# Second normalisation in the scheduled block before the feed-forward: high and low halves of the activations pipelined across calls

A Trainium2 kernel in Tile, reviewed for correctness before it was run.

## The reference

~~~python
import math
import jax, jax.numpy as jnp
from jax import lax
import numpy as np
D_MODEL = 1024
BATCH = 1
SEQ = 512
DEPTH = 1
SSD_D_INNER = 1024
SSD_HEAD_DIM = 64
SSD_HEADS = SSD_D_INNER // SSD_HEAD_DIM
SSD_GROUPS = 2
SSD_STATE = 128
SSD_CONV = 4
SSD_CHUNK = 128
SSD_CONV_DIM = SSD_D_INNER + 2 * SSD_GROUPS * SSD_STATE
ATTN_HEAD_DIM = 128
ATTN_HEADS_PER_GROUP = 4
DILATED_GROUPS = ((128, 1), (512, 4), (2048, 16))
ATTN_HEADS = ATTN_HEADS_PER_GROUP * len(DILATED_GROUPS)
ATTN_WIDTH = ATTN_HEADS * ATTN_HEAD_DIM
ATTN_OUT_WIDTH = ATTN_HEADS_PER_GROUP * ATTN_HEAD_DIM
POOL_WINDOWS = (2, 4, 8, 16)
POOL_WIDTH = 1024
POOL_GROUP_WIDTH = POOL_WIDTH // len(POOL_WINDOWS)
N_BRANCHES = 3
D_FF = 4 * D_MODEL
EPS = 1e-6
IN_SIZES = (SSD_D_INNER, SSD_CONV_DIM, SSD_HEADS, ATTN_WIDTH, ATTN_WIDTH, ATTN_WIDTH, POOL_WIDTH, N_BRANCHES * D_MODEL)
IN_WIDTH = SSD_D_INNER + SSD_CONV_DIM + SSD_HEADS + 3 * ATTN_WIDTH + POOL_WIDTH + N_BRANCHES * D_MODEL
kernel_name = "hybrid_ssd_dilattn_pool_gated"
def _rms(x, w):
    xf = x.astype(jnp.float32)
    y = xf * lax.rsqrt(jnp.mean(xf * xf, axis=-1, keepdims=True) + EPS)
    return (y * w.astype(jnp.float32)).astype(x.dtype)
def _alibi_slopes(n):
    def pow2(k):
        start = 2.0 ** (-8.0 / k)
        return [start ** (i + 1) for i in range(k)]
    if math.log2(n).is_integer():
        s = pow2(n)
    else:
        c = 2 ** math.floor(math.log2(n))
        s = pow2(c) + pow2(2 * c)[0::2][: n - c]
    return np.sort(np.asarray(s, np.float32))[::-1].copy()
def _causal_dwconv(x, w, bias):
    ch = x.shape[-1]
    y = lax.conv_general_dilated(x, w[:, None, :].astype(x.dtype), window_strides=(1,),
                                 padding=[(SSD_CONV - 1, 0)],
                                 dimension_numbers=('NWC', 'WIO', 'NWC'),
                                 feature_group_count=ch)
    return y + bias
def _ssd(xs, dt, A, B, C, D):
    b, S, H, P = xs.shape
    G, N, L = SSD_GROUPS, SSD_STATE, SSD_CHUNK
    J = H // G
    nc = S // L
    xc = xs.reshape(b, nc, L, G, J, P)
    X = xc * dt.reshape(b, nc, L, G, J)[..., None]
    a_cum = jnp.cumsum((dt * A).reshape(b, nc, L, G, J), axis=2)
    Bc = B.reshape(b, nc, L, G, N)
    Cc = C.reshape(b, nc, L, G, N)
    seg = a_cum[:, :, :, None] - a_cum[:, :, None, :]
    causal = jnp.tril(jnp.ones((L, L), bool))[:, :, None, None]
    decay = jnp.exp(jnp.where(causal, seg, -jnp.inf))
    cb = jnp.einsum('bclgn,bcsgn->bclsg', Cc, Bc)
    y_diag = jnp.einsum('bclsgj,bcsgjp->bclgjp', cb[..., None] * decay, X)
    Xd = X * jnp.exp(a_cum[:, :, -1:] - a_cum)[..., None]
    states = jnp.einsum('bclgn,bclgjp->bcgjpn', Bc, Xd)
    chunk_decay = jnp.exp(a_cum[:, :, -1])
    def step(h, inp):
        st, dec = inp
        return dec[..., None, None] * h + st, h
    h0 = jnp.zeros((b, G, J, P, N), X.dtype)
    _, prev = lax.scan(step, h0, (jnp.moveaxis(states, 1, 0), jnp.moveaxis(chunk_decay, 1, 0)))
    prev = jnp.moveaxis(prev, 0, 1)
    y_off = jnp.einsum('bclgn,bcgjpn->bclgjp', Cc, prev) * jnp.exp(a_cum)[..., None]
    y = y_diag + y_off + D.reshape(G, J)[:, :, None] * xc
    return y.reshape(b, S, H * P)
def _dilated_window_attn(q, k, v, steps, dilation, slopes):
    b, S, h, e = q.shape
    n = S // dilation
    nb = -(-n // steps)
    n_pad = nb * steps
    def to_sub(t):
        t = t.reshape(b, n, dilation, h, e).transpose(0, 3, 2, 1, 4)
        return jnp.pad(t, ((0, 0), (0, 0), (0, 0), (0, n_pad - n), (0, 0)))
    qs, ks, vs = to_sub(q), to_sub(k), to_sub(v)
    qb = qs.reshape(b, h, dilation, nb, steps, e)
    def band(t):
        tp = jnp.pad(t, ((0, 0), (0, 0), (0, 0), (steps, 0), (0, 0)))
        prev = tp[:, :, :, :n_pad].reshape(b, h, dilation, nb, steps, e)
        cur = t.reshape(b, h, dilation, nb, steps, e)
        return jnp.concatenate([prev, cur], axis=4)
    kb, vb = band(ks), band(vs)
    s = jnp.einsum('bhdnqe,bhdnke->bhdnqk', qb, kb) * (e ** -0.5)
    qi = jnp.arange(steps)[:, None]
    kj = jnp.arange(2 * steps)[None, :]
    rel = qi + steps - kj
    blk = jnp.arange(nb)[:, None, None]
    valid = (rel >= 0) & (rel <= steps) & (blk * steps + kj - steps >= 0)
    alibi = -slopes[:, None, None] * (rel * dilation).astype(jnp.float32)
    s = jnp.where(valid, s + alibi[:, None, None], -jnp.inf)
    lse = jax.nn.logsumexp(s, axis=-1)
    p = jnp.exp(s - lse[..., None])
    o = jnp.einsum('bhdnqk,bhdnke->bhdnqe', p, vb)
    o = o.reshape(b, h, dilation, n_pad, e)[:, :, :, :n].transpose(0, 3, 2, 1, 4).reshape(b, S, h, e)
    lse = lse.reshape(b, h, dilation, n_pad)[:, :, :, :n].transpose(0, 3, 2, 1).reshape(b, S, h)
    return o, lse
def _multi_scale_pool(u, w_mix):
    b, S, _ = u.shape
    ug = u.reshape(b, S, len(POOL_WINDOWS), POOL_GROUP_WIDTH)
    cs = jnp.cumsum(ug, axis=1)
    t = jnp.arange(S)
    outs = []
    for gi, w in enumerate(POOL_WINDOWS):
        csg = cs[:, :, gi]
        shifted = jnp.pad(csg, ((0, 0), (w, 0), (0, 0)))[:, :S]
        count = jnp.minimum(t + 1, w).astype(jnp.float32)[None, :, None]
        outs.append((csg - shifted) / count - ug[:, :, gi])
    pooled = jnp.stack(outs, axis=2)
    return jnp.einsum('bsgi,gio->bsgo', pooled, w_mix).reshape(b, S, POOL_WIDTH)
def _hybrid_mixer(h, w_in, conv_w, conv_b, dt_bias, a_log, d_skip, ssd_norm_w, w_ssd_out,
                  q_norm_w, k_norm_w, w_attn_out, w_pool_mix, pool_scale, w_pool_out, w_out, slopes):
    f32 = jnp.float32
    dtype = h.dtype
    b, S, _ = h.shape
    splits = np.cumsum(IN_SIZES)[:-1].tolist()
    z, xbc, dt_raw, q, k, v, u, gates = jnp.split(h @ w_in, splits, axis=-1)
    xbc = jax.nn.silu(_causal_dwconv(xbc, conv_w, conv_b)).astype(f32)
    xs, Bm, Cm = jnp.split(xbc, [SSD_D_INNER, SSD_D_INNER + SSD_GROUPS * SSD_STATE], axis=-1)
    dt = jax.nn.softplus(dt_raw.astype(f32) + dt_bias.astype(f32))
    A = -jnp.exp(a_log.astype(f32))
    y = _ssd(xs.reshape(b, S, SSD_HEADS, SSD_HEAD_DIM), dt, A,
             Bm.reshape(b, S, SSD_GROUPS, SSD_STATE), Cm.reshape(b, S, SSD_GROUPS, SSD_STATE),
             d_skip.astype(f32))
    y = (y * jax.nn.silu(z.astype(f32))).reshape(b, S, SSD_GROUPS, SSD_D_INNER // SSD_GROUPS)
    y = (y * lax.rsqrt(jnp.mean(y * y, axis=-1, keepdims=True) + EPS)).reshape(b, S, SSD_D_INNER)
    y_ssd = (y * ssd_norm_w.astype(f32)).astype(dtype) @ w_ssd_out
    qh = _rms(q.reshape(b, S, ATTN_HEADS, ATTN_HEAD_DIM).astype(f32), q_norm_w)
    kh = _rms(k.reshape(b, S, ATTN_HEADS, ATTN_HEAD_DIM).astype(f32), k_norm_w)
    vh = v.reshape(b, S, ATTN_HEADS, ATTN_HEAD_DIM).astype(f32)
    outs, lses = [], []
    for gi, (win, dil) in enumerate(DILATED_GROUPS):
        sl = slice(gi * ATTN_HEADS_PER_GROUP, (gi + 1) * ATTN_HEADS_PER_GROUP)
        o, lse = _dilated_window_attn(qh[:, :, sl], kh[:, :, sl], vh[:, :, sl], win // dil, dil, slopes[gi])
        outs.append(o)
        lses.append(lse)
    wts = jax.nn.softmax(jnp.stack(lses, axis=0), axis=0)
    o = jnp.sum(wts[..., None] * jnp.stack(outs, axis=0), axis=0).reshape(b, S, ATTN_OUT_WIDTH)
    y_attn = o.astype(dtype) @ w_attn_out
    y_pool = (_multi_scale_pool(u.astype(f32), w_pool_mix) * pool_scale).astype(dtype) @ w_pool_out
    g_ssd, g_attn, g_pool = jnp.split(jax.nn.sigmoid(gates.astype(f32)).astype(dtype), N_BRANCHES, axis=-1)
    return (g_ssd * y_ssd + g_attn * y_attn + g_pool * y_pool) @ w_out
def setup_inputs(seed: int = 0) -> dict:
    key = jax.random.key(seed)
    ks = jax.random.split(key, 24)
    n = jax.random.normal
    L, D = DEPTH, D_MODEL
    u01 = jax.random.uniform(ks[9], (L, SSD_HEADS))
    dt0 = jnp.exp(u01 * (math.log(0.1) - math.log(0.001)) + math.log(0.001))
    return {
        "x": n(ks[0], (BATCH, SEQ, D), jnp.float32),
        "c": n(ks[1], (BATCH, D), jnp.float32),
        "w_ada": n(ks[2], (L, D, 6 * D)) * D ** -0.5,
        "b_ada": n(ks[3], (L, 6 * D)) * 0.01,
        "norm1_w": 1.0 + 0.05 * n(ks[4], (L, D)),
        "norm2_w": 1.0 + 0.05 * n(ks[5], (L, D)),
        "w_in": n(ks[6], (L, D, IN_WIDTH)) * D ** -0.5,
        "conv_w": n(ks[7], (L, SSD_CONV, SSD_CONV_DIM)) * SSD_CONV ** -0.5,
        "conv_b": n(ks[8], (L, SSD_CONV_DIM)) * 0.01,
        "dt_bias": dt0 + jnp.log(-jnp.expm1(-dt0)),
        "a_log": jnp.log(jax.random.uniform(ks[10], (L, SSD_HEADS), minval=1.0, maxval=16.0)),
        "d_skip": 1.0 + 0.05 * n(ks[11], (L, SSD_HEADS)),
        "ssd_norm_w": 1.0 + 0.05 * n(ks[12], (L, SSD_D_INNER)),
        "w_ssd_out": n(ks[13], (L, SSD_D_INNER, D)) * SSD_D_INNER ** -0.5,
        "q_norm_w": 1.0 + 0.05 * n(ks[14], (L, ATTN_HEAD_DIM)),
        "k_norm_w": 1.0 + 0.05 * n(ks[15], (L, ATTN_HEAD_DIM)),
        "w_attn_out": n(ks[16], (L, ATTN_OUT_WIDTH, D)) * ATTN_OUT_WIDTH ** -0.5,
        "w_pool_mix": n(ks[17], (L, len(POOL_WINDOWS), POOL_GROUP_WIDTH, POOL_GROUP_WIDTH)) * POOL_GROUP_WIDTH ** -0.5,
        "pool_scale": 1.0 + 0.05 * n(ks[18], (L, POOL_WIDTH)),
        "w_pool_out": n(ks[19], (L, POOL_WIDTH, D)) * POOL_WIDTH ** -0.5,
        "w_out": n(ks[20], (L, D, D)) * D ** -0.5,
        "w_ff1": n(ks[21], (L, D, D_FF)) * D ** -0.5,
        "w_ff2": n(ks[22], (L, D_FF, D)) * D_FF ** -0.5,
    }
def reference(x, c, w_ada, b_ada, norm1_w, norm2_w, w_in, conv_w, conv_b, dt_bias, a_log, d_skip,
              ssd_norm_w, w_ssd_out, q_norm_w, k_norm_w, w_attn_out, w_pool_mix, pool_scale,
              w_pool_out, w_out, w_ff1, w_ff2):
    cond = jax.nn.silu(c)
    slopes = jnp.asarray(_alibi_slopes(ATTN_HEADS)).reshape(len(DILATED_GROUPS), ATTN_HEADS_PER_GROUP)
    for l in range(DEPTH):
        mod = (cond @ w_ada[l] + b_ada[l])[:, None, :]
        sh1, sc1, g1, sh2, sc2, g2 = jnp.split(mod, 6, axis=-1)
        h = _rms(x, norm1_w[l]) * (1 + sc1) + sh1
        x = x + g1 * _hybrid_mixer(h, w_in[l], conv_w[l], conv_b[l], dt_bias[l], a_log[l], d_skip[l],
                                   ssd_norm_w[l], w_ssd_out[l], q_norm_w[l], k_norm_w[l], w_attn_out[l],
                                   w_pool_mix[l], pool_scale[l], w_pool_out[l], w_out[l], slopes)
        h = _rms(x, norm2_w[l]) * (1 + sc2) + sh2
        x = x + g2 * (jnp.square(jax.nn.relu(h @ w_ff1[l])) @ w_ff2[l])
    return x
_drawn_inputs = setup_inputs
def setup_inputs(seed=0):
    import zlib
    import numpy as np
    out = dict(_drawn_inputs(seed))
    spreads = {}
    factors = {'b_ada': 3.101,
     'conv_b': 8.0,
     'd_skip': 7.707,
     'ssd_norm_w': 3.972,
     'q_norm_w': 8.0,
     'k_norm_w': 8.0,
     'pool_scale': 3.813}
    for name, (base, spread) in spreads.items():
        noise = np.random.default_rng([zlib.crc32(name.encode()), seed]).standard_normal(out[name].shape)
        drawn = base * np.exp(spread * noise) if base else spread * noise
        out[name] = __import__('jax').numpy.asarray(drawn.astype(out[name].dtype))
    for name, factor in factors.items():
        out[name] = (out[name] * factor).astype(out[name].dtype)
    return out
~~~

## The kernel before

This version passed the check below.

Parts that the change does not touch are left out, as marked.

~~~python
import math
from contextlib import ExitStack
import numpy as np
import concourse.bass as bass
import concourse.tile as tile
from concourse import mybir
from concourse._compat import with_exitstack
F32 = mybir.dt.float32
F32R = mybir.dt.float32r
AF = mybir.ActivationFunctionType
ALU = mybir.AluOpType
PSUM = bass.MemoryType.PSUM
AX = mybir.AxisListType.X
P = 128
D = 1024
T = 512
EPS = 1e-6
MASKED = -1.0e30
WINDOWS = (2, 4, 8, 16)
NBLK = 49
WARM = (7, 2, 8, 5, 7)
AHEAD = 300
SOON = 200
# ... lines 24 to 37 left out
COFF, NCONST = _layout()
def _constants():
# ... lines 40 to 48 left out
    edge = np.ones((4, 16), np.float32)
    for gi, w in enumerate(WINDOWS):
        t = np.arange(w)
        edge[gi, :w] = w / (t + 1.0)
    put("edge", np.tile(edge.reshape(1, -1), (P, 1)))
# ... lines 54 to 72 left out
NVCOLS = _at
Z, XS, BCC, Q, K, VV, U, GS, GA, GP = 0, 2, 4, 5, 8, 11, 14, 16, 18, 20
@with_exitstack
def kernel_body(ctx: ExitStack, tc: tile.TileContext, a: dict, out: bass.AP, dbg=None):
    nc = tc.nc
    cpool = ctx.enter_context(tc.tile_pool(name="cpool", bufs=1))
    sm = ctx.enter_context(tc.tile_pool(name="sm", bufs=1))
    raws = ctx.enter_context(tc.tile_pool(name="raws", bufs=4))
    wsp = ctx.enter_context(tc.tile_pool(name="wsp", bufs=3))
    exp = ctx.enter_context(tc.tile_pool(name="exp", bufs=1))
    gp = ctx.enter_context(tc.tile_pool(name="gp", bufs=1))
    dp = ctx.enter_context(tc.tile_pool(name="dp", bufs=1, space=bass.MemoryType.DRAM))
    pp = ctx.enter_context(tc.tile_pool(name="pp", bufs=1, space=PSUM))
# ... lines 86 to 89 left out
    class Slots:
# ... lines 91 to 93 left out
        def take(self, name, dt):
            i = self.idle.pop(0)
            t = self.pool.tile([P, T], dt, tag=f"{self.prefix}{i}", name=uid(name), bufs=1)
            self.used[id(t)] = (i, t)
            return t
        def free(self, t):
            self.idle.append(self.used.pop(id(t))[0])
    sb, banks = Slots(gp, "b", NBLK), Slots(pp, "p", 8)
    def blk(name, dt=F32):
# ... lines 103 to 108 left out
    def doubles(name, tags=("L0", "L1", "N0", "N1")):
        ts = [exp.tile([P, 2, T], F32R, tag=tag, name=uid(name)) for tag in tags]
        return [t[:, i, :] for t in ts for i in range(2)]
    def small(shape, name, bufs=1, dt=F32):
        return sm.tile(shape, dt, tag=name, name=uid(name), bufs=bufs)
# ... lines 114 to 121 left out
    V, S = nc.vector, nc.scalar
    ncut = COFF["al0"][0]
    cst = cpool.tile([P, ncut + 48], F32, name="cst")
# ... lines 125 to 127 left out
    def table(name):
        at, width = COFF[name]
        t = [blk(name) for _ in range(width // T)]
        for i, x in enumerate(t):
            nc.gpsimd.dma_start(x, a["const"][:, at + i * T : at + (i + 1) * T])
        return t
# ... lines 134 to 162 left out
    def spread(r, nb, name):
        rp = psm(name)
        for b in range(nb):
            dg = small([P, P], "diag", 2)
            V.tensor_scalar(dg, ident, r[:, b : b + 1], None, ALU.mult)
            mm(rp[:, b * P : (b + 1) * P], lhsT=ones, rhs=dg, start=True, stop=True)
        return rp
    def add_square(sums, x):
        if sums is None:
# ... lines 172 to 178 left out
        return sums
    modv = small([P, 4, 8], "modv")
    rows, loaded = [(part, k) for part in (2, 3, 4, 5) for k in range(8)], []
    def ada_piece():
        if len(loaded) == 2 or not rows:
            part, k, wa = loaded.pop(0)
            d = small([P, 2], "dot", 4)
            for i in range(2):
                V.scalar_tensor_tensor(wa[i], wa[i], 1.0, crow[i], ALU.mult, ALU.mult, accum_out=d[:, i : i + 1])
            free(*wa)
            V.scalar_tensor_tensor(modv[:, part - 2, k : k + 1], d[:, 0:1], d[:, 1:2], vc("b_ada", part * 8 + k), ALU.add, ALU.add)
        if rows:
            part, k = rows.pop(0)
            wa = [blk("wa") for _ in range(2)]
            for i in range(2):
# ... lines 194 to 205 left out
    def flush():
        while side:
            side.pop(0)()
    def wsplit(raw, shape):
        wh = wsp.tile(shape, F32R, tag="wh", name=uid("wh"))
        wl = wsp.tile(shape, F32R, tag="wl", name=uid("wl"))
        edges[:] = S.copy(wh, raw), V.tensor_tensor(wl, raw, wh.bitcast(F32), ALU.subtract)
        return wh, wl
    def wstream(w, nk, ch, k0=0, ahead=None):
        for kp in range(nk // 2):
            with tc.high_priority(offset=AHEAD if ahead is None else ahead):
                raw = raws.tile([P, 2, T], F32, tag="raw", name=uid("raw"))
# ... lines 218 to 242 left out
    def split(x, name):
        h, l = blk(name + "h", F32R), blk(name + "l", F32R)
        S.copy(h, x)
        V.tensor_tensor(l, x, h.bitcast(F32), ALU.subtract)
        return h, l
    def evac(ps, name, func=AF.Copy):
# ... lines 249 to 258 left out
    E = mybir.EngineType
    with tc.manual_schedule(engines={E.DVE, E.Activation, E.PE, E.SP}):
# ... lines 261 to 269 left out
        def ada_whole(part, k):
            pool, tag = homes["rrrhlhlrrrhlhlhl"[2 * k + 1 - part]]
            w = pool.tile([P, 2, T], F32, tag=tag, name=uid("wada"))
# ... lines 273 to 302 left out
        def w_low(ch, k):
            wh, wl = wparts[ch, k]
            V.tensor_tensor(wl, wt[ch, k], wh.bitcast(F32), ALU.subtract)
            free(wt[ch, k])
        wps = psm("warm")
# ... lines 308 to 355 left out
        warm(WARM[3])
        rp = psm("rx")
        dg = [small([P, P], f"diag{b}") for b in range(4)]
        for b in range(4):
            if b == 0:
                V.tensor_scalar(dg[b], ident, r[:, b : b + 1], None, ALU.mult)
            else:
                S.mul(dg[b], ident, r[:, b : b + 1])
            mm(rp[:, b * P : (b + 1) * P], lhsT=ones, rhs=dg[b], start=True, stop=True)
        warm(WARM[4])
        w_high(Q, 0)
# ... lines 367 to 370 left out
        hh = [cpool.tile([P, T], F32R, name=f"hh{k}", tag=f"hh{k}") for k in range(8)]
        hl = [cpool.tile([P, T], F32R, name=f"hl{k}", tag=f"hl{k}") for k in range(8)]
        rh = doubles("rh")
        rl = [blk(f"rl{k}", F32R) for k in range(8)]
        us = {}
        def by_residue(part, k):
            return S.copy(toks((rh, rl)[part][k], False), toks((hh, hl)[part][k], True).bitcast(F32))
        def normed(k, R, ts=slice(0, T)):
            if k not in us:
                us[k] = blk("u1")
            V.tensor_tensor(us[k][:, ts], xT[k][:, ts], R[:, ts], ALU.mult)
        def modulate(k, o, ts=slice(0, T)):
            S.activation(o[:, ts], us[k][:, ts], AF.Identity, bias=A1[k][:, 1:2], scale=A1[k][:, 0:1])
        def low(k):
            u = us.pop(k)
            i = V.tensor_tensor(hl[k], u, hh[k].bitcast(F32), ALU.subtract)
            free(u, xT[k])
            return i
        ha, hb = slice(0, T // 2), slice(T // 2, T)
        normed(0, rp, ha)
        for i in range(2):
            V.scalar_tensor_tensor(A1[0][:, i : i + 1], d0[:, i : i + 1], pre[:, 0, i : i + 1], d1[:, i : i + 1], ALU.add, ALU.add)
        modulate(0, hh[0], ha)
        normed(0, rp, hb)
        modulate(0, hh[0], hb)
        S.copy(R1, rp)
        free(rp, wps)
        qkw = small([P, 1], "qkw")
        qps = [acc() for _ in range(4)]
        kps = [acc() for _ in range(4)]
        for k in range(8):
            modulate(k, us[k])
            w_low(Q, k)
            w_low(K, k)
# ... lines 405 to 447 left out
    def take_k(ps):
        ks, rk = take(ps, "k")
        for tb in range(4):
            kv = ks[tb].rearrange("p (h e) -> p h e", h=4)
            with tc.high_priority(offset=SOON):
                V.tensor_tensor(kv, kv, rk[:, tb * 4 : tb * 4 + 4].unsqueeze(2).broadcast_to([P, 4, P]), ALU.mult)
        return ks
    def take_v(ps):
        return evac(ps, "v")
    def prob_ap(pt, gi, b):
# ... lines 458 to 460 left out
        return pt[0][:, b * P : (b + 1) * P]
    def scores(gi, qs, rq, ks):
        mx, zs = small([P, 16], f"mx{gi}"), small([P, 16], f"zs{gi}")
        nmx = small([P, 16], "nmx", 2)
        nkey = 2 * P if gi == 0 else P
        pr, turned, tab = [], {}, []
        def turn(h):
# ... lines 468 to 477 left out
            for tb in range(4):
                nc.tensor.transpose(tp[:, tb * P : (tb + 1) * P], ks[tb][:, hs], ident)
            S.activation(kT, tp, AF.Copy, scale=qkw)
            free(tp)
            if h == 3:
                free(*qs, *ks)
            turned[h] = qT, kT
        def score(h):
            qT, kT = turned.pop(h)
            mxh = mx[:, h * 4 : h * 4 + 4]
            al = tab[h * nkey // T][:, h * nkey % T : h * nkey % T + nkey]
# ... lines 489 to 535 left out
    def weight(mine, other, name):
        M, e, f, t = (small([P, 16], name + x) for x in "Mefz")
        V.tensor_tensor(M, mine[:, 0, :], other[:, 0, :], ALU.max)
        V.tensor_tensor(e, mine[:, 0, :], M, ALU.subtract)
        V.tensor_tensor(f, other[:, 0, :], M, ALU.subtract)
        S.activation(e, e, AF.Exp)
        S.activation(f, f, AF.Exp)
# ... lines 543 to 548 left out
    def joint(stats):
# ... lines 550 to 552 left out
        V.tensor_tensor(m12[:, 0, :], m1, m2, ALU.max)
        V.tensor_tensor(d1, m1, m12[:, 0, :], ALU.subtract)
        V.tensor_tensor(d2, m2, m12[:, 0, :], ALU.subtract)
        S.activation(d1, d1, AF.Exp)
        S.activation(d2, d2, AF.Exp)
# ... lines 558 to 569 left out
    def attn_turn(h, probs, fs):
        res = []
        for gi in range(3):
# ... lines 573 to 576 left out
            pT = [blk("pT") for _ in pt]
            for half in range(len(pt)):
                tp = psm("pT")
                lo = P if (gi == 0 and half == 0) else 0
# ... lines 581 to 586 left out
    def attn_out(h, pTs, vals):
# ... lines 588 to 605 left out
        with tc.high_priority(offset=SOON):
            st["edges"] = S.copy(oh[h], op), V.tensor_tensor(ol[h], op, oh[h].bitcast(F32), ALU.subtract)
        free(op)
    halves = ta, tb = slice(0, T // 2), slice(T // 2, T)
    def input_sums(xh, xl):
        tq = []
        def piece(k):
            def go():
                t1, t2, x, y = (blk("tq") for _ in range(4))
                V.tensor_tensor(t1, xh[k].bitcast(F32), xl[k].bitcast(F32), ALU.add)
                V.tensor_tensor(t2, xh[k + 4].bitcast(F32), xl[k + 4].bitcast(F32), ALU.add)
                V.tensor_tensor(x[:, ta], t1[:, tb], t1[:, ta], ALU.subtract)
                V.tensor_tensor(x[:, tb], t2[:, tb], x[:, ta], ALU.subtract)
                V.tensor_tensor(y[:, ta], t2[:, tb], t1[:, tb], ALU.subtract)
                V.tensor_tensor(y[:, tb], t2[:, ta], x[:, tb], ALU.subtract)
                tq.append((split(x, "tx"), split(y, "ty")))
                free(t1, t2, x, y)
            return go
        return tq, [piece(k) for k in range(4)]
    def seven_products(w, ch, xh, xl, tq, last=False):
        L, N, H = [], [], []
        in_b = lambda row, ts: lambda k: (xh[4 * row + k][:, ts], xl[4 * row + k][:, ts])
        in_t = lambda n: lambda k: tuple(t[:, halves[n % 2]] for t in tq[k][n // 2])
        quarters = lambda t: t.rearrange("p i (n c) -> p (i n) c", n=2)
        lo, hi = ta, tb
        with tc.high_priority(offset=AHEAD):
            for m in range(2):
                L.append(exp.tile([P, 2, T], F32, tag=f"L{m}", name=uid("rawl")))
                H.append(raws.tile([P, 2, T], F32, tag="raw", name=uid("raw")))
                nc.sync.dma_start(L[m], w[ch, m])
                nc.sync.dma_start(H[m], w[ch, 2 + m])
            def parts(srcs):
                wh = wsp.tile([P, 2, T], F32R, tag="wh", name=uid("wh"))
                wl = wsp.tile([P, 2, T], F32R, tag="wl", name=uid("wl"))
                outs = [(wh, wl)] if len(srcs) == 1 else [(quarters(wh)[:, 2 * m : 2 * m + 2, :], quarters(wl)[:, 2 * m : 2 * m + 2, :]) for m in range(2)]
                for x, (h, l) in zip(srcs, outs):
                    S.copy(h, x)
                    V.tensor_tensor(l, x, h.bitcast(F32), ALU.subtract)
                return wh, wl
            a00 = parts([L[m][:, :, lo] for m in range(2)])
            for m in range(2):
                n = exp.tile([P, 2, T], F32, tag=f"N{m}", name=uid("wsum"))
                V.tensor_tensor(n[:, :, lo], L[m][:, :, hi], H[m][:, :, hi], ALU.add)
                V.tensor_tensor(L[m][:, :, hi], L[m][:, :, lo], L[m][:, :, hi], ALU.subtract)
                V.tensor_tensor(n[:, :, hi], n[:, :, lo], L[m][:, :, lo], ALU.subtract)
                V.tensor_tensor(L[m][:, :, lo], H[m][:, :, lo], n[:, :, hi], ALU.subtract)
                N.append(n)
        def pair(p, cols):
# ... lines 654 to 656 left out
        def product(ps, k0, ws, b, first=False):
            for k, (wh, wl) in enumerate(ws, k0):
                bh, bl = b(k)
                for j in range(2):
                    o, cs = ps[:, j * 256 : j * 256 + 256], slice(j * P, (j + 1) * P)
                    for n, (x, y) in enumerate(((wh, bl), (wh, bh), (wl, bh))):
                        mm(o, lhsT=x[:, cs], rhs=y, start=first and k == 0 and j == 0 and n == 0, stop=k == 3 and n == 2, skip_group_check=True)
        def keep(ps):
# ... lines 665 to 674 left out
        X, Z = acc(), acc()
        product(X, 0, quarter(a00), in_b(0, ta), first=True)
        p1 = keep(X)
        for m in range(2):
# ... lines 679 to 692 left out
        Y = acc()
        product(Y, 0, quarter(a01), in_b(1, ta), first=True)
        add(0, ta, Y, p1)
        for m in range(2):
            with tc.high_priority(offset=AHEAD):
# ... lines 698 to 708 left out
        with tc.high_priority(offset=SOON):
            for j in range(2):
                S.copy(rs[2 + j][:, ta], X[:, j * 256 : j * 256 + 256])
        free(X)
        if last:
# ... lines 714 to 745 left out
    def ssd_steps():
# ... lines 747 to 753 left out
        with tc.high_priority(offset=SOON):
            S.copy(wd[:, :, :16], wdt)
            V.tensor_tensor(wd[:, :, 16:], wdt, wd[:, :, :16].bitcast(F32), ALU.subtract)
        yield
        dps = psm("dt")
# ... lines 759 to 801 left out
        S.activation(dec, cps[:, 64:128], AF.Exp, scale=-1.0)
        V.tensor_tensor(dst, pc, cps[:, 64:128], ALU.subtract)
        free(cps)
        S.activation(dst, dst, AF.Exp)
# ... lines 806 to 809 left out
        pt, prow = blk("pcT"), dp.tile([16, T], F32, name="prow")
# ... lines 811 to 823 left out
    def ssd_states(g, xs, BC):
        BT, CT = BC[g], BC[2 + g]
# ... lines 826 to 868 left out
    def ssd_heads(g, j, xs, z):
# ... lines 870 to 877 left out
        for half in range(2):
            hd, M, fs = g * 8 + 2 * j + half, Ms[half], slice(64 * half, 64 * half + 64)
            S.activation(e[fs, P:], M[fs, P:], AF.Exp, scale=-1.0)
            for c in range(4):
# ... lines 882 to 885 left out
                else:
                    V.tensor_scalar(M[:, cs], M[:, cs], pc[:, hc], 0.0, ALU.subtract, ALU.max)
            S.activation(M, M, AF.Exp, scale=-1.0)
            V.tensor_tensor(M, M, cb, ALU.mult)
# ... lines 890 to 926 left out
    def pool(half):
        us = evac(gemm_feat(w_in, 8, U + half, hh, hl), "u")
        for j in range(4):
            gi = 2 * half + j // 2
            u = us[j]
            cur, d = u, 1
            while d < WINDOWS[gi]:
# ... lines 934 to 939 left out
            V.tensor_tensor(cur[:, : d - 1], cur[:, : d - 1], C("edge")[:, gi * 16 : gi * 16 + d - 1], ALU.mult)
            V.scalar_tensor_tensor(cur, cur, 1.0 / d, u, ALU.mult, ALU.subtract)
            free(u)
            x, y = split(cur, "pd")
            free(cur)
            dh.append(x)
            dl.append(y)
    mixw, stage = [], []
    def mix_weights(n):
        raw = raws.tile([P, 2, T], F32, tag="raw", name=uid("wmix"))
        for i in range(2):
            nc.sync.dma_start(raw[:, i, :].rearrange("p (k c) -> p k c", k=2), a["w_pool_mix"][2 * n + i])
        wh, wl = (exp.tile([P, 2, T], F32R, tag=f"{x}{n}", name=uid("wm" + x)) for x in "LN")
        S.copy(wh, raw)
        V.tensor_tensor(wl, raw, wh.bitcast(F32), ALU.subtract)
        mixw.extend([t[:, i, :].rearrange("p (k c) -> p k c", k=2) for t in (wh, wl)] for i in range(2))
    def pool_mix(gi):
        wh, wl = mixw[gi]
        if gi == 0:
            stage.extend(blk("pool", F32R) for _ in range(4))
        for m in range(2):
            ps = psm("mix")
            cs = slice(m * P, (m + 1) * P)
            for k in range(2):
                mm3(ps, wh[:, k, cs], wl[:, k, cs], dh[2 * gi + k], dl[2 * gi + k], k == 0, k == 1)
            x, y = stage[2 * m : 2 * m + 2]
            S.activation(x, ps, AF.Copy, scale=vc("pool_scale", gi * 2 + m))
            V.scalar_tensor_tensor(y, ps, vc("pool_scale", gi * 2 + m), x.bitcast(F32), ALU.mult, ALU.subtract)
            free(ps)
            for t, l in ((x, ph_), (y, pl_)):
                l.append(dp.tile([P, T], F32, name=uid("pool")))
                nc.gpsimd.dma_start(l[-1], t.bitcast(F32))
        if gi == 3:
            free(*stage)
        free(*dh[2 * gi : 2 * gi + 2], *dl[2 * gi : 2 * gi + 2])
    yh, yl, dh, dl, ph_, pl_ = [], [], [], [], [], []
    def next_of(gen):
        def step():
            next(gen, None)
        return step
    def do(gen, n):
        side.extend([next_of(gen)] * n)
    def call(f, *args):
        side.append(lambda: f(*args))
    probs, vals, stats, pTs, oh, ol = [], [], [], [], [], []
    def turn_head(h):
        pTs.append(attn_turn(h, probs, st["fs"]))
    def out_head(h):
        attn_out(h, pTs[h], vals)
        if h == 3:
            for v in vals:
                free(*v)
    def do_joint():
        st["fs"] = joint(stats)
    def take_x(g):
        ps = evac(gemm_feat(w_in, 8, XS + g, hh, hl), "xc")
        return [conv_silu(ps[j], 4 * g + j) for j in range(4)]
    def take_z(g):
        return evac(gemm_feat(w_in, 8, Z + g, hh, hl), "z", AF.Silu)
    def rest(n):
        side.extend([lambda: None] * n)
    def do_heads(g, xs, z):
        gens = [ssd_heads(g, j, xs, z) for j in range(4)]
        side.append(lambda: next(gens[0]))
        for j in range(-1, 4):
            def go(j=j):
                for i in (j + 2, j + 1, j):
                    if 0 <= i < 4:
                        next(gens[i], None)
            side.append(go)
        rest(1)
        call(ssd_scale, g)
        call(ssd_norm, g, xs)
    with tc.issue_after(edgeV.ins), tc.issue_after(edgeS.ins):
        qs, rq = take(qps, "q")
        ks = take_k(kps)
        do(ssd_steps(), 5)
        scores(0, qs, rq, ks)
        qps = gemm_tok(w_in, 8, Q + 1, rh, rl, 0)
    for gi in (1, 2):
        if gi > 1:
            qps = gemm_tok(w_in, 8, Q + gi, rh, rl)
        qs, rq = take(qps, "q")
        kps = gemm_tok(w_in, 8, K + gi, rh, rl)
        ks = take_k(kps)
        flush()
        rest(gi - 1)
        scores(gi, qs, rq, ks)
    st["pace"] = 1
    vals.append(take_v(gemm_tok(w_in, 8, VV, hh, hl)))
    call(do_joint)
    vals.append(take_v(gemm_tok(w_in, 8, VV + 1, rh, rl)))
    for h in range(4):
        call(turn_head, h)
    vals.append(take_v(gemm_tok(w_in, 8, VV + 2, rh, rl)))
    free(*rl)
    for h in range(4):
        call(out_head, h)
    ps = evac(gemm_feat(w_in, 8, BCC, hh, hl), "xc")
    with tc.issue_after(st["edges"][0].ins), tc.issue_after(st["edges"][1].ins):
        BC = [conv_silu(ps[i], 8 + i) for i in range(4)]
    xs0 = take_x(0)
    rest(1)
    do(ssd_states(0, xs0, BC), 6)
    z0 = take_z(0)
    do_heads(0, xs0, z0)
    xs1 = take_x(1)
    z1 = take_z(1)
    do(ssd_states(1, xs1, BC), 6)
    sg = gate(GA, 0)
    do_heads(1, xs1, z1)
    project(a["w_attn_out"], 4, 0, oh, ol, sg, first=True)
    sg = gate(GA, 1)
    project(a["w_attn_out"], 4, 1, oh, ol, sg, first=True)
    show("oT", [h.bitcast(F32) for h in oh + ol])
    tq, sums = input_sums(hh, hl)
    pool(0)
    call(mix_weights, 0)
    pool(1)
    call(pool_mix, 0)
    side.append(lambda: (mix_weights(1), pool_mix(1)))
    rest(1)
    call(pool_mix, 2)
    call(pool_mix, 3)
    sg = gate(GS, 0)
    project(a["w_ssd_out"], 8, 0, yh, yl, sg)
    flush()
    side.extend(sums)
    sg = gate(GS, 1)
    project(a["w_ssd_out"], 8, 1, yh, yl, sg)
    flush()
    def again(l, name):
        for i, d in enumerate(l):
            l[i] = blk(name, F32R)
            nc.gpsimd.dma_start(l[i], d)
    again(ph_, "poolh")
    again(pl_, "pooll")
    for ch in range(2):
        sg = gate(GP, ch, tq, ch == 1)
        project(a["w_pool_out"], 8, ch, ph_, pl_, sg, last=True)
    flush()
    assert not background
    show("mixed", [h.bitcast(F32) for h in mh + ml])
    A2 = small([P, 8], "A2")
    V.scalar_tensor_tensor(A2, modv[:, 2, :], 1.0, vc("norm2_w", 0, 8), ALU.add, ALU.mult)
    xT = [blk(f"xr{k}") for k in range(8)]
    for k in range(8):
        nc.sync.dma_start(xT[k], a["x"][k])
    def resident(w, ch, n, homes=()):
        res, homes = [], list(homes)
        for kp in range(n // 2):
            with tc.high_priority(offset=AHEAD):
                raw = raws.tile([P, 2, T], F32, tag="raw", name=uid("raw"))
                nc.sync.dma_start(raw, w[ch, kp])
                if n // 2 - kp <= len(homes) // 2:
                    wh, wl = (exp.tile([P, 2, T], F32R, tag=homes.pop(0), name=uid("wrx")) for _ in range(2))
                    S.copy(wh, raw)
                    V.tensor_tensor(wl, raw, wh.bitcast(F32), ALU.subtract)
                    res.extend((wh[:, i, :], wl[:, i, :]) for i in range(2))
                else:
                    for i in range(2):
                        res.append(split(raw[:, i, :], "wr"))
        return res
    ops = gemm_feat(a["w_out"], 8, 0, mh, ml)
    sums = None
    for d in range(4):
        V.scalar_tensor_tensor(xT[d], ops[d], modv[:, 0, d : d + 1], xT[d], ALU.mult, ALU.add)
        sums = add_square(sums, xT[d])
    free(*ops)
    wres, wres1 = resident(a["w_out"], 1, 8), resident(a["w_ff1"], 0, 8, ("L0", "L1", "N0", "N1"))
    gh = [cpool.tile([P, T], F32R, name=f"gh{k}", tag=f"hh{k}") for k in range(8)]
    gl = [cpool.tile([P, T], F32R, name=f"gl{k}", tag=f"hl{k}") for k in range(8)]
    hw = T // 2
    E = mybir.EngineType
    with tc.manual_schedule(engines={E.DVE, E.Activation, E.PE}):
        junk2 = small([P, 1], "junk1")
        S.activation(junk2, sums[:, 0:1], AF.Sqrt)
        tmp = crow
        turn_of = [0]
        def half_tile():
            i = turn_of[0] = (turn_of[0] + 1) % 4
            return tmp[i // 2][:, i % 2 * hw : (i % 2 + 1) * hw]
        def out_block(ts, j):
            ps, cs = acc(), slice(j * P, (j + 1) * P)
            for k in range(8):
                wh, wl = wres[k]
                mm3(ps[:, : ts.stop - ts.start], wh[:, cs], wl[:, cs], mh[k][:, ts], ml[k][:, ts], k == 0, k == 7)
            return ps
        def residual(ts, j, ps):
            d = 4 + j
            V.scalar_tensor_tensor(xT[d][:, ts], ps[:, : ts.stop - ts.start], modv[:, 0, d : d + 1], xT[d][:, ts], ALU.mult, ALU.add)
            free(ps)
            sq = tmp[0] if ts.stop - ts.start == T else half_tile()
            S.activation(sq, xT[d][:, ts], AF.Square)
            if j < 3:
                V.tensor_tensor(sums[:, ts], sums[:, ts], sq, ALU.add)
            return sq
        def sum_tokens(ts, sq):
            sp = psm("r2")
            for b in range(2):
                mm(sp[:, b : b + 1], lhsT=sums[:, ts][:, b * P : (b + 1) * P], rhs=ones[:, 0:1], start=True, stop=False)
                mm(sp[:, b : b + 1], lhsT=sq[:, b * P : (b + 1) * P], rhs=ones[:, 0:1], start=False, stop=True)
            return sp
        us = {}
        def high2(ts, rp, k):
            u = us[k] = half_tile()
            V.scalar_tensor_tensor(u, xT[k][:, ts], A2[:, k : k + 1], rp[:, :hw], ALU.mult, ALU.mult)
            S.activation(gh[k][:, ts], u, AF.Identity, bias=modv[:, 1, k : k + 1])
        def low2(ts, k):
            V.scalar_tensor_tensor(gl[k][:, ts], us.pop(k), modv[:, 1, k : k + 1], gh[k][:, ts].bitcast(F32), ALU.add, ALU.subtract)
        def norm2(ts, rp, ks):
            for n, k in enumerate(ks):
                high2(ts, rp, k)
                if n > 0:
                    low2(ts, ks[n - 1])
            low2(ts, ks[-1])
        def ff_rows(ts, ks):
            for k in ks:
                wh, wl = wres1[k]
                for j in range(4):
                    o, cs = ff[j][:, ts], slice(j * P, (j + 1) * P)
                    for n, (x, y) in enumerate(((wh, gl), (wh, gh), (wl, gh))):
                        mm(o, lhsT=x[:, cs], rhs=y[k][:, ts], start=k == 0 and n == 0 and ts.start == 0, stop=k == 7 and n == 2, skip_group_check=True)
        def scale(sp):
            r = rsqrt_small(sp[:, :2], D, "r22")
            free(sp)
            return r
        both = slice(0, T)
        residual(both, 0, out_block(both, 0))
        for j in range(1, 4):
            sq = residual(ta, j, out_block(ta, j))
        ps = out_block(tb, 1)
        r = scale(sum_tokens(ta, sq))
        residual(tb, 1, ps)
        ps = out_block(tb, 2)
        rp = spread(r, 2, "r2")
        norm2(ta, rp, (0, 1))
        residual(tb, 2, ps)
        norm2(ta, rp, (2,))
        sq = residual(tb, 3, out_block(tb, 3))
        ff = [acc() for _ in range(4)]
        ff_rows(ta, (0,))
        sp = sum_tokens(tb, sq)
        norm2(ta, rp, (3,))
        r = scale(sp)
        norm2(ta, rp, (4,))
        ff_rows(ta, (1, 2))
        rpb = spread(r, 2, "r2")
        norm2(tb, rpb, range(5))
        ff_rows(ta, (3, 4))
        ff_rows(tb, range(5))
        for k in range(5, 8):
            norm2(ta, rp, (k,))
            norm2(tb, rpb, (k,))
        free(rp, rpb)
        ff_rows(both, range(5, 8))
    free(sums, *mh, *ml)
    for w in wres + wres1[:4]:
        free(*w)
    show("x1", xT)
    show("h2", [h.bitcast(F32) for h in gh + gl])
    full = slice(0, T)
    acts = {}
    def parts_of(c, rs):
        acts[c] = []
        for r in rs:
            acts[c].append(split(r, "a"))
            free(r)
    def square_relu(c, ps):
        rs = []
        for j in range(4):
            r = blk("relu")
            for p, ts in ps[j]:
                S.activation(r[:, ts], p[:, : ts.stop - ts.start], AF.Relu)
                free(p)
            V.tensor_tensor(r, r, r, ALU.mult)
            rs.append(r)
        parts_of(c, rs)
    def first_chunk(c):
        rs = seven_products(a["w_ff1"], c, gh, gl, tq, c == 7)
        for r in rs:
            V.scalar_tensor_tensor(r, r, 0.0, r, ALU.max, ALU.mult)
        parts_of(c, rs)
    def residual2(ch, j, ts, p, out_now):
        d = 4 * ch + j
        with tc.high_priority(offset=SOON):
            V.scalar_tensor_tensor(xT[d][:, ts], p[:, : ts.stop - ts.start], modv[:, 3, d : d + 1], xT[d][:, ts], ALU.mult, ALU.add)
        free(p)
        if out_now:
            (nc.scalar if j % 2 == 0 or ts.start else nc.sync).dma_start(out[d][:, ts], xT[d][:, ts])
    def second(c):
        xh, xl = zip(*acts[c])
        for ch in range(2):
            if c < 7 or ch == 0:
                for j, p in enumerate(gemm_feat(a["w_ff2"], 4, ch, xh, xl, k0=4 * c)):
                    residual2(ch, j, full, p, c == 7)
            else:
                ws = [(wh, wl) for _, wh, wl in wstream(a["w_ff2"], 4, ch, 4 * c)]
                for j, ts in ((0, full), (1, full), (2, full), (3, ta), (3, tb)):
                    p, cs = acc(), slice(j * P, (j + 1) * P)
                    for k, (wh, wl) in enumerate(ws):
                        mm3(p[:, : ts.stop - ts.start], wh[:, cs], wl[:, cs], xh[k][:, ts], xl[k][:, ts], k == 0, k == 3)
                    residual2(ch, j, ts, p, True)
        for t in acts.pop(c):
            free(*t)
    square_relu(0, [[(ff[j], full)] for j in range(4)])
    square_relu(1, [[(p, full)] for p in gemm_feat(a["w_ff1"], 8, 1, gh, gl)])
    tq, pieces = input_sums(gh, gl)
    for f in pieces:
        f()
    second(0)
    for c in range(2, 8):
        first_chunk(c)
        second(c - 1)
    second(7)
_INS = ["x", "c", "w_ada", "b_ada", "norm1_w", "norm2_w", "w_in", "conv_w", "conv_b", "dt_bias", "a_log", "d_skip",
        "ssd_norm_w", "w_ssd_out", "q_norm_w", "k_norm_w", "w_attn_out", "w_pool_mix", "pool_scale", "w_pool_out",
        "w_out", "w_ff1", "w_ff2"]
def _laid_out(inputs):
    f = {name: np.asarray(inputs[name]) for name in _INS}
    def tiles(w):
        k, n = w.shape
        return w.reshape(k // 256, 2, P, n // T, T).transpose(3, 0, 2, 1, 4)
    w_in = f["w_in"][0]
    g = {
        "x": f["x"][0].T.reshape(8, P, T),
        "c": f["c"],
        "w_ada": f["w_ada"][0].T.reshape(48, P, D),
        "vec": np.concatenate([f[name].reshape(-1, P) for name in VCOLS]).T,
        "hvec": np.concatenate([f[name].reshape(1, 16) for name in ("dt_bias", "a_log", "d_skip")], 1),
        "w_in": tiles(np.concatenate([w_in[:, :2560], w_in[:, 2576:]], 1)),
        "w_dt": w_in[:, 2560:2576].reshape(8, P, 16).transpose(1, 0, 2),
        "w_pool_mix": f["w_pool_mix"][0].reshape(4, 2, P, 256).transpose(0, 2, 1, 3),
    }
    for name in ("w_ssd_out", "w_attn_out", "w_pool_out", "w_out", "w_ff1", "w_ff2"):
        g[name] = tiles(f[name][0])
    g["const"] = _constants()
    return {name: np.ascontiguousarray(v) for name, v in g.items()}
def kernel(**inputs):
    import concourse.bacc as _bacc
    from concourse.bass_utils import run_bass_kernel_spmd as _run
    nc = _bacc.Bacc("TRN2", target_bir_lowering=False, num_devices=1)
    arrays, args = {}, {}
    for name, v in _laid_out(inputs).items():
        arrays[f"in_{name}_dram"] = v
        args[name] = nc.dram_tensor(f"in_{name}_dram", v.shape, mybir.dt.from_np(v.dtype), kind="ExternalInput").ap()
    o = nc.dram_tensor("out_0_dram", (8, P, T), F32, kind="ExternalOutput").ap()
    with tile.TileContext(nc) as tc:
        kernel_body(tc, args, o)
    r = _run(nc, [arrays], core_ids=[0])
    return np.ascontiguousarray(r.results[0]["out_0_dram"].reshape(D, T).T).reshape(1, T, D)
~~~

## The change

The high/low split of the second normalised activation is software-pipelined across calls of `norm2`, not only inside one call. Each `high2` is queued in `late`, and the matching `low2` is issued behind the next `high2`, so VectorE need not wait for ScalarE's result at the end of every call. The pending scratch tiles are keyed by token half and block, so work on both halves can overlap. Block 4 of the first half also moves behind the spread of the second half's scale, which lets that scale reach the PE sooner.

~~~diff
--- before.py
+++ after.py
@@ -1141,19 +1141,20 @@
                 mm(sp[:, b : b + 1], lhsT=sq[:, b * P : (b + 1) * P], rhs=ones[:, 0:1], start=False, stop=True)
             return sp
         us = {}
         def high2(ts, rp, k):
-            u = us[k] = half_tile()
+            u = us[ts.start, k] = half_tile()
             V.scalar_tensor_tensor(u, xT[k][:, ts], A2[:, k : k + 1], rp[:, :hw], ALU.mult, ALU.mult)
             S.activation(gh[k][:, ts], u, AF.Identity, bias=modv[:, 1, k : k + 1])
         def low2(ts, k):
-            V.scalar_tensor_tensor(gl[k][:, ts], us.pop(k), modv[:, 1, k : k + 1], gh[k][:, ts].bitcast(F32), ALU.add, ALU.subtract)
+            V.scalar_tensor_tensor(gl[k][:, ts], us.pop((ts.start, k)), modv[:, 1, k : k + 1], gh[k][:, ts].bitcast(F32), ALU.add, ALU.subtract)
+        late = []
         def norm2(ts, rp, ks):
-            for n, k in enumerate(ks):
+            for k in ks:
                 high2(ts, rp, k)
-                if n > 0:
-                    low2(ts, ks[n - 1])
-            low2(ts, ks[-1])
+                late.append((ts, k))
+                if len(late) > 1:
+                    low2(*late.pop(0))
         def ff_rows(ts, ks):
             for k in ks:
                 wh, wl = wres1[k]
                 for j in range(4):
@@ -1180,18 +1181,20 @@
         ff = [acc() for _ in range(4)]
         ff_rows(ta, (0,))
         sp = sum_tokens(tb, sq)
         norm2(ta, rp, (3,))
+        low2(*late.pop())
         r = scale(sp)
-        norm2(ta, rp, (4,))
         ff_rows(ta, (1, 2))
         rpb = spread(r, 2, "r2")
+        norm2(ta, rp, (4,))
         norm2(tb, rpb, range(5))
         ff_rows(ta, (3, 4))
         ff_rows(tb, range(5))
         for k in range(5, 8):
             norm2(ta, rp, (k,))
             norm2(tb, rpb, (k,))
+        low2(*late.pop())
         free(rp, rpb)
         ff_rows(both, range(5, 8))
     free(sums, *mh, *ml)
     for w in wres + wres1[:4]:
~~~

## The check

The check is the build for the chip, then a run in the instruction-level simulator with its race detector on. The run must end, and the outputs must be finite and agree with the reference within bounds. The ways it can end:

A. it passes
B. a data race: two accesses to the same memory (SBUF, PSUM or DRAM) that nothing orders, a PSUM bank conflict among them
C. a semaphore race: a wait that different increments can meet, or an increment or clear that is not ordered with a wait and can change what the wait sees
D. deadlock or hang: instructions wait on each other for ever, whether the build finds the cycle, the simulator stops, or the run times out
E. NaN or inf turns up in an output or on the way
F. wrong values: finite, but they differ from the reference by more than the check allows
G. a read of memory that was never written or still holds another tile's data, or an access out of bounds
H. the build refuses the kernel: no space, an operand or instruction that the hardware rules do not allow, or a check of the builder such as low-precision accumulation
I. the chip stops the program with an error

## The review, before the run

DVE, Activation and PE run in written order inside `tc.manual_schedule`, and the placement of each deferred `low2` decides what the matmuls see. The tile framework orders a read only after writes that were traced before it.

**`gl` halves: writer `low2` on VectorE, reader `ff_rows` on PE. This is the riskiest part.** Tracing `late`:

- `norm2(ta, rp, (0, 1))` emits low(ta,0) and leaves (ta,1).
- `norm2(ta, rp, (2,))` emits low(ta,1) and leaves (ta,2).
- `ff_rows(ta, (0,))` needs `gl[0][:, ta]`, which is written.
- `norm2(ta, rp, (3,))` emits low(ta,2). The explicit `low2(*late.pop())` emits low(ta,3), so `late` is empty.
- `ff_rows(ta, (1, 2))` finds both blocks written.
- `norm2(ta, rp, (4,))` only queues (ta,4), because the length is 1.
- `norm2(tb, rpb, range(5))` emits low(ta,4), then low(tb,0) to low(tb,3). It leaves (tb,4) in `late`.
- `ff_rows(ta, (3, 4))` finds both blocks written.
- `ff_rows(tb, range(5))` reads `gl[4][:, tb]` through the `(wh, gl)` term at k=4. low(tb,4) has not been issued.

That `low2` appears only in the next loop, when `norm2(ta, rp, (5,))` makes the queue two long. No drain stands between `norm2(tb, rpb, range(5))` and `ff_rows(tb, range(5))`. The old `norm2` ended with `low2(ts, ks[-1])`, which covered this.

**What the read meets.** `gl[4]` is a fresh tile under tag `hl4` of `cpool` (bufs=1), the slot that held `hl[4]`. By then low(ta,4) has written columns 0 to 255, so the tile has its slot. Columns 256 to 511 still hold the bytes of the old `hl[4]`. The matmul has no earlier writer to wait for, and the late `low2` is ordered after it as a write after read. So there is neither a race nor a hang: the premature read happens every run, and the simulator refuses bytes that belong to an earlier tile. Without that check the bytes would be finite low-order residuals of the first normalised activation, a small wrong contribution rather than NaN.

**`gh`.** `high2(tb, rpb, 4)` is issued before `ff_rows(tb, range(5))`, so `gh[4][:, tb]` is safe.

**Final loop.** Its calls emit low(tb,4), then the lows of blocks 5 to 7 up to (ta,7). The closing `low2(*late.pop())` emits (tb,7) before `ff_rows(both, range(5, 8))`. Safe.

**Scratch ring `half_tile`, four halves of `crow`.** At most two entries of `us` are live. `sq` from `residual(tb, 3, ...)` sits in half 1. `sum_tokens(tb, sq)` reads it before any new half is taken, and half 1 is next taken by high(tb,1), behind a tracked read. Pending (ta,2) in half 0 is consumed while high(ta,3) uses half 2. Pending (tb,4) in half 0 is consumed after high(ta,5) takes half 1. No slot is overwritten while pending.

**Keys of `us`.** `us[ts.start, k]` and `us.pop((ts.start, k))` match, and each pair is pushed and popped once.

**PSUM.** `norm2` takes no bank. Four `ff` banks, `rp` and `rpb` make six, plus `sp`, which `scale` frees before the second spread. `free(rp, rpb)` follows every `high2`. The start flag for `ff` is raised only at `ts.start == 0`, k=0; the tb columns overwrite because their bits are clear. This is unchanged.

**Order of engines.** Moving `norm2(ta, rp, (4,))` behind `spread` creates no cycle. `spread` needs only `r`, and `ff_rows(ta, (1, 2))` needs only lows already issued.

**Numerics and dtypes.** The `low2` arithmetic is unchanged.

The place that deserves the least trust is `ff_rows(tb, range(5))` at k=4, one `low2` too early.

A 3%, B 1%, C 0%, D 1%, E 1%, F 5%, G 86%, H 3%, I 0%

Forecast: G

## The result

The version read memory that it had not written, or went out of bounds.

~~~text
RuntimeError: Attempt to read data for sbuf tensor gl4_6636 (id: 1123) accessed memory that's potentially conflicting with
  - hl4_258 (line 372, id: 75)
~~~

## The repair

A later version passed the same check. Against the failing version:

~~~diff
--- before.py
+++ after.py
@@ -1183,20 +1183,22 @@
         sp = sum_tokens(tb, sq)
         norm2(ta, rp, (3,))
         low2(*late.pop())
         r = scale(sp)
         ff_rows(ta, (1, 2))
         rpb = spread(r, 2, "r2")
         norm2(ta, rp, (4,))
         norm2(tb, rpb, range(5))
         ff_rows(ta, (3, 4))
+        norm2(ta, rp, (5,))
         ff_rows(tb, range(5))
-        for k in range(5, 8):
+        norm2(tb, rpb, (5,))
+        for k in range(6, 8):
             norm2(ta, rp, (k,))
             norm2(tb, rpb, (k,))
         low2(*late.pop())
         free(rp, rpb)
         ff_rows(both, range(5, 8))
     free(sums, *mh, *ml)
     for w in wres + wres1[:4]:
         free(*w)
     show("x1", xT)
~~~

## Why

**The lines.** The old `norm2` closed every call with `low2(ts, ks[-1])`. The new one puts each block in `late` and emits a low half only when `len(late) > 1`, so each call leaves one low half unissued. The caller must push another block or drain the queue before PE reads that low half. In one place it does neither:

```
norm2(tb, rpb, range(5))
ff_rows(ta, (3, 4))
ff_rows(tb, range(5))
```

**The count.**
- `late` is empty after the explicit `low2(*late.pop())` that follows `norm2(ta, rp, (3,))`.
- `norm2(ta, rp, (4,))` pushes (ta,4) and emits nothing, because the length is 1.
- The five trips of `norm2(tb, rpb, range(5))` push (tb,0) to (tb,4). They emit the lows of (ta,4), (tb,0), (tb,1), (tb,2) and (tb,3).
- (tb,4) stays in `late`. Its high half `gh[4][:, tb]` has been written; `gl[4][:, tb]` has not.
- `ff_rows(ta, (3, 4))` reads only `ta` columns, which are written.
- `ff_rows(tb, range(5))` passes k = 0 to 3. At k = 4, j = 0, the first product is the pair `(wh, gl)`, which reads `gl[4][:, tb]`.
- The missing `low2` comes only later, in the loop, when `norm2(ta, rp, (5,))` makes the queue two long.

**The message.** `gl[4]` is allocated with `tag=f"hl{k}"` from `cpool`, which has `bufs=1`, so it reuses the slot of `hl[4]`. Its first write, the low of (ta,4), took the slot and filled columns 0 to 255. Columns 256 to 511 still belonged to the older tile. The read of `gl4_6636` therefore meets `hl4_258`. The line 372 given there is the allocation of `hl`, counting on from the marker for lines 367 to 370.

This is not a race. The read precedes its writer in the traced order, so no edge from `low2` to the matmul exists. The late write is merely ordered behind the read.

**The repair.** The curing line is `norm2(ta, rp, (5,))`, placed before `ff_rows(tb, range(5))`. It pushes (ta,5), the length becomes 2, and the low of (tb,4) is emitted. Now `gl[4][:, tb]` has a writer traced before the matmul, and the framework orders the two. This is a cure: the right data is written before it is read. VectorE still has the high of (ta,5) to do between the high and the low of (tb,4), so the pipelining survives.

`norm2(tb, rpb, (5,))` and `for k in range(6, 8):` are bookkeeping. They keep block 5 of the second half and stop block 5 of the first from being done twice. The order of `norm2` calls, and so of `half_tile` takes, is the same as before; only `norm2(ta, rp, (5,))` changed its position against `ff_rows`. The final `low2(*late.pop())` still drains (tb,7).

The re-keyed `us` and the move of `norm2(ta, rp, (4,))` behind `spread` stay in the passing version and have no part in the fault. An explicit `low2(*late.pop())` before `ff_rows(tb, range(5))` should also cure it, at the price of the wait the change tried to remove (not run).

**Not settled.** The message names neither the reading instruction nor its columns. That it is the k = 4 matmul on the `tb` half follows from the count: no other read of `gl[4]` comes before its writer.

## On a chip

By the code, yes: every run would multiply `wh` by the second-half columns of the old `hl[4]`, which are finite low-order residuals of the first normalisation, and the true low part of block 4 would be left out of the `tb` columns of `ff` for feed-forward chunk 0. Nothing in the code suggests a hang or an error, and the later readers of `gl` come after the late write. The size of the error, and whether it would exceed the bounds, is not run.

## The review in hindsight

The review was right in both cause and letter. The deciding step was to write out the contents of `late` after each call and to set them against what each `ff_rows` reads. That gave "It leaves (tb,4) in `late`" and then "low(tb,4) has not been issued".

A second step fixed the letter. The review followed the tag `hl4` with `bufs=1` to see that the low of (ta,4) had already claimed the slot, so the other columns held an earlier tile's bytes. It then noted that a read traced before its writer has nothing to wait for. That ruled out a race or a hang and left a refused read, which the message confirms with the tiles `gl4` and `hl4`.

Of the places it closed as safe, the scratch ring, the keys of `us`, the final drain and the PSUM banks stand unchanged in the version that passed.

## What to carry to other kernels

When the last step of a helper is deferred into a queue that outlives the call, list what is pending at every consumer after each call, and find the line that drains it before that consumer. Automatic dependency tracking orders a read only after writes traced before it, so a write issued too late shows up here as a read of stale bytes and not as a race. A tile that takes over a slot and is written in parts can hide such a gap from a reader: one half being written says nothing of the other.
